# A change to a kernel

A Trainium2 kernel in raw Bass. Each change is traced through the code before it is run; then its result is given, and at the end why.

## The inputs

From the reference program:

~~~python
D_MODEL = 1024
BATCH = 1
SEQ = 256
DEPTH = 1
GRID_W = 64
CTX_LEN = 256
RET_HEADS = 4
RET_QK_DIM = 256
RET_V_DIM = 512
RET_QK_W = RET_HEADS * RET_QK_DIM
RET_V_W = RET_HEADS * RET_V_DIM
RET_CHUNK = 128
CONV_W = D_MODEL
CONV_K = 3
N_BRANCH = 2
N_GROUPS = 4
EXPERTS_PER_GROUP = 8
N_EXPERTS = N_GROUPS * EXPERTS_PER_GROUP
EXPERT_HIDDEN = 512
TOP_K_IN_GROUP = 2
ROPE_BASE = 10000.0
NORM_EPS = 1e-6
GN_EPS = 1e-5
OFF_Q = 0
OFF_K = OFF_Q + RET_QK_W
OFF_V = OFF_K + RET_QK_W
OFF_G = OFF_V + RET_V_W
OFF_CB = OFF_G + RET_V_W
OFF_CC = OFF_CB + CONV_W
OFF_CH = OFF_CC + CONV_W
OFF_GATE = OFF_CH + CONV_W
PROJ_W = OFF_GATE + N_BRANCH * D_MODEL
kernel_name = "hybrid_retention_shortconv_hmoe_dit"
_drawn_inputs = setup_inputs
def setup_inputs(seed: int = 0) -> dict:
    key = jax.random.key(seed)
    ks = jax.random.split(key, 24)
    nrm = jax.random.normal
    f32 = jnp.float32
    base_decay = -(5.0 + jnp.arange(RET_HEADS, dtype=f32)) * np.float32(np.log(2.0))
    return {
        'x': nrm(ks[0], (BATCH, SEQ, D_MODEL), f32),
        'c': nrm(ks[1], (BATCH, D_MODEL), f32),
        'ctx': nrm(ks[2], (BATCH, CTX_LEN, D_MODEL), f32),
        'c_ctx': nrm(ks[3], (D_MODEL,), f32),
        'w_mod': nrm(ks[4], (DEPTH, D_MODEL, 6 * D_MODEL), f32) * (0.5 * D_MODEL ** -0.5),
        'b_mod': nrm(ks[5], (DEPTH, 6 * D_MODEL), f32) * 0.02,
        'norm1_w': 1.0 + 0.02 * nrm(ks[6], (DEPTH, D_MODEL), f32),
        'norm2_w': 1.0 + 0.02 * nrm(ks[7], (DEPTH, D_MODEL), f32),
        'w_in': nrm(ks[8], (DEPTH, D_MODEL, PROJ_W), f32) * D_MODEL ** -0.5,
        'ret_log_decay': base_decay[None, None, :] + 0.1 * nrm(ks[9], (DEPTH, 2, RET_HEADS), f32),
        'ret_gn_w': 1.0 + 0.02 * nrm(ks[10], (DEPTH, RET_V_W), f32),
        'w_ret_o': nrm(ks[11], (DEPTH, RET_V_W, D_MODEL), f32) * RET_V_W ** -0.5,
        'conv_w': nrm(ks[12], (DEPTH, CONV_K, CONV_W), f32) * CONV_K ** -0.5,
        'w_conv_o': nrm(ks[13], (DEPTH, CONV_W, D_MODEL), f32) * CONV_W ** -0.5,
        'w_out': nrm(ks[14], (DEPTH, D_MODEL, D_MODEL), f32) * D_MODEL ** -0.5,
        'router_group_w': nrm(ks[15], (DEPTH, D_MODEL, N_GROUPS), f32) * D_MODEL ** -0.5,
        'router_group_b': 0.01 * nrm(ks[16], (DEPTH, N_GROUPS), f32),
        'router_expert_w': nrm(ks[17], (DEPTH, D_MODEL, N_EXPERTS), f32) * D_MODEL ** -0.5,
        'router_expert_b': 0.01 * nrm(ks[18], (DEPTH, N_EXPERTS), f32),
        'expert_w13': nrm(ks[19], (DEPTH, N_EXPERTS, D_MODEL, 2 * EXPERT_HIDDEN), f32) * D_MODEL ** -0.5,
        'expert_w2': nrm(ks[20], (DEPTH, N_EXPERTS, EXPERT_HIDDEN, D_MODEL), f32) * EXPERT_HIDDEN ** -0.5,
        'final_norm_w': 1.0 + 0.02 * nrm(ks[21], (D_MODEL,), f32),
    }
def setup_inputs(seed=0):
    import zlib
    import numpy as np
    out = dict(_drawn_inputs(seed))
    spreads = {}
    factors = {'norm1_w': 5.032,
     'norm2_w': 18.278,
     'ret_gn_w': 64.0,
     'router_group_b': 64.0,
     'router_expert_b': 64.0,
     'final_norm_w': 7.457}
    for name, (base, spread) in spreads.items():
        noise = np.random.default_rng([zlib.crc32(name.encode()), seed]).standard_normal(out[name].shape)
        drawn = base * np.exp(spread * noise) if base else spread * noise
        out[name] = jnp.asarray(drawn.astype(out[name].dtype))
    for name, factor in factors.items():
        out[name] = (out[name] * factor).astype(out[name].dtype)
    return out
~~~

## The kernel

This version passes the check below. Parts that the changes do not touch are left out, as marked.

~~~python
from contextlib import ExitStack
import numpy as np
import concourse.bass as bass
from concourse import mybir
F32 = mybir.dt.float32
F32R = mybir.dt.float32r
I32 = mybir.dt.int32
ACT = mybir.ActivationFunctionType
ALU = mybir.AluOpType
AX = mybir.AxisListType
P = 128
D = 1024
T = 256
GRID = 64
H = 4
QK = 256
DV = 512
KT = D // P
NE = 32
NG = 4
EPG = 8
HID = 512
CAP = 64
NORM_EPS = 1e-6
GN_EPS = 1e-5
BIG = 3.0e38
W_Q, W_K, W_V, W_G, W_CB, W_CC, W_CH, W_GATE = 0, 2, 4, 8, 12, 14, 16, 18
RAW = 3
HL = 2
HLB = 3
STEPS = ([("TV", 0), ("XT", 0), ("XT", 1), ("XT", 2)]
         + [(k, j) for j in range(4) for k in ("M", "MC")]
         + [("K", 0), ("Q", 0), ("V", 0), ("S", 0), ("G", 0), ("PV", 0), ("V", 1), ("M", 4), ("T", 0), ("RO", 0),
            ("M", 5), ("S", 1), ("G", 1), ("PV", 1), ("K", 1), ("M", 6), ("T", 1), ("RO", 1),
            ("M", 7), ("Q", 1), ("V", 2), ("S", 2), ("G", 2), ("PV", 2), ("V", 3), ("M", 8), ("T", 2), ("RO", 2),
            ("M", 9), ("S", 3), ("G", 3), ("PV", 3), ("CH", 0), ("M", 10), ("T", 3), ("RO", 3),
            ("CC", 0), ("CB", 0), ("CH", 1), ("CC", 1), ("CO", 0), ("CB", 1), ("GA", 0), ("CO", 1),
            ("GA", 1), ("GB", 0), ("M", 11), ("GB", 1), ("MB", 4), ("MB", 5), ("WO", 0), ("WO", 1),
            ("MA", 6), ("MA", 7), ("MB", 8), ("MB", 9), ("HT", 0), ("MA", 10), ("MA", 11), ("LG", 0), ("PS", 0)])
M_BANK = {4: 4, 5: 0, 6: 4, 7: 0, 8: 4, 9: 0, 10: 4}
CHUNKED = ("M", "K", "Q", "V", "G", "RO", "CH", "CC", "CB", "CO", "GA", "GB", "WO")
CHUNKS = [s for s in STEPS if s[0] in CHUNKED]
C0 = len(CHUNKS)
assert C0 % RAW == 0
ACT_KINDS = ("TV", "XT", "M", "K", "V", "S", "G", "PV", "T", "CH", "CB", "GA", "GB", "MA", "HT", "LG")
DVE_KINDS = ("TV", "XT", "MC", "MB", "K", "Q", "V", "S", "PV", "T", "RO", "CC", "CB", "CO", "GA", "GB",
             "WO", "HT", "LG", "PS")
def pe_count(step):
    return STEPS.index(step) + 1
def act_count(step):
    return sum(s[0] in ACT_KINDS for s in STEPS[:STEPS.index(step) + 1])
def dve_count(step):
    return sum(s[0] in DVE_KINDS for s in STEPS[:STEPS.index(step) + 1])
def block_kernel(nc, x, c, ctx_in, c_ctx, w_mod, b_mod, norm1_w, norm2_w, w_in, ret_log_decay, ret_gn_w,
# ... lines 55 to 57 left out
    with stack:
        def sem(name):
            return stack.enter_context(nc.semaphore(name))
        BASE = -(-nc.sbuf_base // 64) * 64
        def at(name, kib, shape, dt=F32):
            return nc.alloc_sbuf_tensor_at(name, shape, dt, offset=BASE + int(kib * 1024))
# ... lines 64 to 66 left out
        hxh = at("hxh", 112, [P, KT, T], F32R)
        hxl = at("hxl", 120, [P, KT, T], F32R)
        hch = at("hch", 128, [P, KT, T], F32R)
        hcl = at("hcl", 136, [P, KT, T], F32R)
# ... lines 71 to 83 left out
        yth = at("yth", 180, [P, 4, T], F32R)
        ytl = at("ytl", 184, [P, 4, T], F32R)
# ... lines 86 to 114 left out
        def small(name, shape, dt=F32):
            n = 1
            for s in shape[1:]:
                n *= s
            t = at(name, small_at[0], shape, dt)
            small_at[0] += -(-n * 4 // 32) * 32 / 1024
            return t
# ... lines 122 to 149 left out
        mask = at("mask", 175.5, [P, 2, NE])
        ps = stack.enter_context(nc.psum_tensor("ps", [P, 8, 512], F32))
        landed = [sem(f"landed{i}") for i in range(RAW)]
        hi_done, lo_done, chunk_done = sem("hi_done"), sem("lo_done"), sem("chunk_done")
        pe_step, act_step, dve_step = sem("pe_step"), sem("act_step"), sem("dve_step")
        act_chain, dve_chain = sem("act_chain"), sem("dve_chain")
        in_landed = {n: sem(f"in_{n}") for n in ("consts", "vecs", "x", "ctx", "decay", "xres", "norm2", "router", "finw")}
# ... lines 157 to 173 left out
        fin_ready = sem("fin_ready")
        def k_rows(w, rows=8):
            return w.rearrange("(k p) n -> p k n", p=P)
        w_in_v = k_rows(w_in[0])
# ... lines 178 to 182 left out
        w2_v = expert_w2[0].rearrange("e (k p) n -> e p k n", p=P)
        def wide(t):
            return t[:, :, :].rearrange("p (k a) n -> p k (a n)", a=2)
        def col512(v, j):
            return v[:, :, 512 * j:512 * (j + 1)]
        def chunk_source(kind, j):
            at_col = {"K": W_K, "Q": W_Q, "V": W_V, "G": W_G, "CB": W_CB, "CC": W_CC, "CH": W_CH,
                      "GA": W_GATE, "GB": W_GATE + 2}
            if kind == "M":
                return False, col512(w_mod_v, j)
            if kind == "WO":
                return False, col512(w_out_v, j)
            if kind == "RO":
                return True, w_ro_v[j]
            if kind == "CO":
                return True, w_co_v[j]
            return False, col512(w_in_v, at_col[kind] + j)
        class Chain:
            def __init__(self, eng, s):
                self.eng, self.s, self.n = eng, s, 0
            def link(self, ins):
                self.n += 1
                ins.then_inc(self.s, 1)
                self.eng.wait_ge(self.s, self.n)
        def split_hi(eng, raw_slot, lands, part_slot):
            eng.wait_ge(landed[raw_slot], lands)
            for half in range(2):
                k = slice(4 * half, 4 * half + 4)
                eng.activation(hi[part_slot][:, k, :], raw[raw_slot][:, k, :], ACT.Copy).then_inc(hi_done, 1)
        def split_lo(eng, j, raw_slot, part_slot):
            for half in range(2):
                k = slice(4 * half, 4 * half + 4)
                eng.wait_ge(hi_done, 2 * j + half + 1)
                eng.tensor_tensor(lo[part_slot][:, k, :], raw[raw_slot][:, k, :], hi[part_slot][:, k, :],
                                  ALU.subtract).then_inc(lo_done, 1)
        def mixer_slot_free(eng, j):
            if j >= HL:
                eng.wait_ge(pe_step, pe_count(CHUNKS[j - HL]))
        def mixer_hi(eng, j):
            mixer_slot_free(eng, j)
            split_hi(eng, j % RAW, 16 * (j // RAW + 1), j % HL)
        def mixer_lo(eng, j):
            mixer_slot_free(eng, j)
            split_lo(eng, j, j % RAW, j % HL)
        def first_half(i, s):
            return (i, 0) if isinstance(i, int) and i == 0 and s == 0 else (i, 3 * s - 1)
        def second_weights(i, s):
            return (i, 3 * s + 1)
        def number(r, place):
            return C0 + 3 * NE * r + 6 * place[0] + place[1]
        def lands_of(r, place):
            return 16 * (C0 // RAW + NE * r + 2 * place[0] + place[1] // RAW + 1)
        def expert_slot_free(eng, r, place):
            m = number(r, place) - C0
            if isinstance(m, int) and m < HLB:
                eng.wait_ge(pe_step, pe_count(CHUNKS[C0 - 2 + min(m, 1)]))
            else:
                eng.wait_ge(chunk_done, m - HLB + 1)
        def expert_hi(eng, r, place):
            expert_slot_free(eng, r, place)
            split_hi(eng, place[1] % RAW, lands_of(r, place), place[1] % HLB)
        def expert_lo(eng, r, place):
            expert_slot_free(eng, r, place)
            split_lo(eng, number(r, place), place[1] % RAW, place[1] % HLB)
        def nxt(place):
            return place[0], place[1] + 1
        block = stack.enter_context(nc.Block())
        @block.sync
        def _(sp):
            sp.dma_start(vrow[0:8, :], c[0].rearrange("(k p) -> k p", p=P)).then_inc(in_landed["vecs"], 16)
            sp.dma_start(vrow[8:16, :], c_ctx.rearrange("(k p) -> k p", p=P)).then_inc(in_landed["vecs"], 16)
            sp.dma_start(vrow[16:24, :], norm1_w[0].rearrange("(k p) -> k p", p=P)).then_inc(in_landed["vecs"], 16)
            sp.dma_start(vrow[24:40, :], ret_gn_w[0].rearrange("(k p) -> k p", p=P)).then_inc(in_landed["vecs"], 16)
            sp.dma_start(vrow[40:64, :], conv_w[0].rearrange("t (k p) -> (t k) p", p=P)).then_inc(in_landed["vecs"], 16)
            sp.dma_start(xtok[:, 0:2, :], x[0].rearrange("(b p) n -> p b n", p=P)).then_inc(in_landed["x"], 16)
            sp.dma_start(xtok[:, 2:4, :], ctx_in[0].rearrange("(b p) n -> p b n", p=P)).then_inc(in_landed["ctx"], 16)
            for j, (kind, n) in enumerate(CHUNKS):
                if j >= RAW:
                    sp.wait_ge(lo_done, 2 * (j - RAW) + 2)
                wide_chunk, src = chunk_source(kind, n)
                dst = wide(raw[j % RAW]) if wide_chunk else raw[j % RAW][:, :, :]
                sp.dma_start(dst, src).then_inc(landed[j % RAW], 16)
            def load(r, place, src):
                slot = place[1] % RAW
                sp.wait_ge(lo_done, 2 * number(r, place) - 2 * RAW + 2)
                wide_chunk = src.shape[1] == 4
                sp.dma_start(wide(raw[slot]) if wide_chunk else raw[slot][:, :, :], src).then_inc(landed[slot], 16)
            def one_round(r):
                def expert(i, s):
                    e = 2 * i + s
                    p13 = first_half(i, s)
                    load(r, p13, w13_v[e][:, :, 0:512])
                    load(r, nxt(p13), w13_v[e][:, :, 512:1024])
                    if not (isinstance(e, int) and e == 0):
                        load(r, second_weights(i, s), w2_v[e - 1])
                for s in range(2):
                    expert(0, s)
                with sp.Fori(1, NE // 2) as i:
                    for s in range(2):
                        expert(i, s)
                load(r, (NE // 2 - 1, 5), w2_v[NE - 1])
            one_round(0)
            sp.wait_ge(routed, 1)
            rounds = sp.value_load(rounds_i[0:1, 0:1], min_val=1, max_val=4)
            with sp.If(rounds > 1):
                with sp.Fori(1, rounds) as r:
                    one_round(r)
            for b in range(2):
                sp.wait_ge(fin_ready, b + 1)
                sp.dma_start(out[0, b * P:(b + 1) * P, :], hx2[:, b, :]).then_inc(out_done, 16)
            sp.wait_ge(out_done, 32)
        @block.gpsimd
        def _(pool):
            for n, (tile, shape) in enumerate(CONSTS):
                dst = {"ident": ident, "rope": rope, "dist": dist, "slot_no": slot_no, "ident2": ident2, "desc": desc}.get(tile)
                if dst is None:
                    continue
                lo_col = CONST_AT[tile]
                src = consts[:, lo_col:lo_col + shape]
                flat = dst[:] if len(dst.shape) == 2 else dst[:].rearrange(
                    "p a t -> p (a t)" if len(dst.shape) == 3 else "p a b t -> p (a b t)")
                pool.dma_start(flat, src).then_inc(in_landed["consts"], 16)
            pool.dma_start(selc[:, :], consts[0:5, CONST_AT["selc"]:CONST_AT["selc"] + 2]).then_inc(in_landed["consts"], 16)
            pool.dma_start(selm[:, :], consts[0:40, CONST_AT["selm"]:CONST_AT["selm"] + 8]).then_inc(biases_landed, 16)
            pool.dma_start(lgd[:, :], ret_log_decay[0].rearrange("d h -> (d h)").partition_broadcast(P))\
                .then_inc(in_landed["decay"], 16)
            pool.memset(eps[:, 0:1], NORM_EPS)
            pool.memset(eps[:, 1:2], GN_EPS).then_inc(made, 1)
            for j in range(4):
                if j >= 2:
                    pool.wait_ge(pe_step, pe_count(("MC", j - 2)))
                pool.dma_start(mrow[4:5, j % 2, :], b_mod[0:1, 512 * j:512 * (j + 1)]).then_inc(brow_landed[j % 2], 16)
            pool.wait_ge(pe_step, pe_count(("MC", 3)))
            pool.dma_start(mstack[32:40, :], b_mod[0, 2048:].rearrange("(r n) -> r n", n=512)).then_inc(biases_landed, 16)
            for j in range(4, 12):
                pool.wait_ge(act_step, act_count(("M", j)))
                pool.dma_start(mstack[4 * (j - 4):4 * (j - 3), :], mrow[0:4, 0, :]).then_inc(stacked, 16)
            pool.wait_ge(pe_step, pe_count(("GB", 1)))
            pool.dma_start(xres[:, :, :], x[0].rearrange("(b p) n -> p b n", p=P)).then_inc(in_landed["xres"], 16)
            pool.wait_ge(dve_step, dve_count(("GB", 1)))
            pool.wait_ge(act_step, act_count(("GB", 1)))
            pool.dma_start(norm2[:, :], norm2_w[0].partition_broadcast(P)).then_inc(in_landed["norm2"], 16)
            pool.dma_start(rw[:, :, 0:NG], router_group_w[0].rearrange("(k p) n -> p k n", p=P)).then_inc(in_landed["router"], 16)
            pool.dma_start(rw[:, :, NG:], router_expert_w[0].rearrange("(k p) n -> p k n", p=P)).then_inc(in_landed["router"], 16)
            pool.dma_start(rbias[:, 0:NG], router_group_b[0].partition_broadcast(P)).then_inc(in_landed["router"], 16)
            pool.dma_start(rbias[:, NG:], router_expert_b[0].partition_broadcast(P)).then_inc(in_landed["router"], 16)
            pool.dma_start(tri[:, :], consts[:, CONST_AT["tri"]:CONST_AT["tri"] + P]).then_inc(in_landed["router"], 16)
            pool.dma_start(ones[:, :], consts[:, CONST_AT["ones"]:CONST_AT["ones"] + P]).then_inc(in_landed["router"], 16)
            pool.memset(zrow[:, :], 0.0).then_inc(made, 1)
            pool.wait_ge(pe_step, pe_count(("MA", 11)))
            pool.dma_start(finw[:, :], final_norm_w.partition_broadcast(P)).then_inc(in_landed["finw"], 16)
        @block.tensor
        def _(pe):
            def after(act=None, dve=None):
                if act is not None:
                    pe.wait_ge(act_step, act_count(act))
                if dve is not None:
                    pe.wait_ge(dve_step, dve_count(dve))
            chunk_no = [0]
            def next_chunk():
                j = chunk_no[0]
                chunk_no[0] += 1
                pe.wait_ge(lo_done, 2 * j + 2)
                return hi[j % HL], lo[j % HL]
            def features_out(wh, wl, banks, operands, rows=8, tiles=4):
                for f in range(tiles):
                    col = slice(f * P, (f + 1) * P)
                    for o, (xh, xl, where) in enumerate(operands):
                        dst = banks(f, o)
                        for k in range(rows):
                            pe.matmul(dst, wh[:, k, col], xh[:, k, :], start=(k == 0), stop=False)
                            pe.matmul(dst, wh[:, k, col], xl[:, k, :], start=False, stop=False)
                            last = pe.matmul(dst, wl[:, k, col], xh[:, k, :], start=False, stop=(k == rows - 1))
                return last
            def tokens_out(dst, stat_h, stat_l, wh, wl):
                for k in range(8):
                    pe.matmul(dst, stat_h(k), wh[:, k, :], start=(k == 0), stop=False)
                    pe.matmul(dst, stat_l(k), wh[:, k, :], start=False, stop=False)
                    last = pe.matmul(dst, stat_h(k), wl[:, k, :], start=False, stop=(k == 7))
                return last
            def half_banks(first):
                return lambda f, o: ps[:, first + f // 2, T * (f % 2):T * (f % 2 + 1)]
            for step in STEPS:
# ... lines 366 to 380 left out
                elif kind == "M":
# ... lines 382 to 387 left out
                        7: (("K", 1), ("K", 1)), 8: (None, ("PV", 2)), 9: (("V", 3), None),
                        10: (None, ("PV", 3)), 11: (None, ("CO", 1))}.get(j, (("TV", 0), ("TV", 0)))
                    after(act=act_reader, dve=dve_reader)
                    for k in range(8):
                        pe.matmul(ps[0:4, bank, :], cs[:, k, :], wh[:, k, :], start=(k == 0), stop=False)
                        last = pe.matmul(ps[0:4, bank, :], cs[:, k, :], wl[:, k, :], start=False, stop=(k == 7))
                elif kind == "MC":
                    after(act=("M", j))
                    if j >= 1:
                        after(dve=("MC", j - 1))
# ... lines 398 to 410 left out
                elif kind == "K":
# ... lines 412 to 415 left out
                    else:
                        after(act=("M", 5), dve=("V", 1))
                    last = features_out(wh, wl, lambda f, o: ps[:, f, T * o:T * (o + 1)],
                                        [(hxh, hxl, 0), (hch, hcl, 1)])
                elif kind == "Q":
                    wh, wl = next_chunk()
                    if j == 1:
                        after(dve=("RO", 1))
                    last = features_out(wh, wl, half_banks(4), [(hxh, hxl, 0)])
                elif kind == "V":
                    wh, wl = next_chunk()
                    prev = {0: ("K", 0), 1: ("V", 0), 2: ("K", 1), 3: ("V", 2)}[j]
                    after(act=("M", 7) if j == 2 else prev, dve=prev)
                    for t in range(4):
                        sh, sl = (hxh, hxl) if t < 2 else (hch, hcl)
                        b = t % 2
                        last = tokens_out(ps[:, t, :], lambda k: sh[:, k, b * P:(b + 1) * P],
                                          lambda k: sl[:, k, b * P:(b + 1) * P], wh, wl)
                elif kind == "S":
                    after(act=("K", j // 2), dve=("Q", j // 2))
                    if j >= 1:
# ... lines 437 to 442 left out
                elif kind == "G":
                    wh, wl = next_chunk()
                    if j >= 1:
                        after(dve=("RO", j - 1))
                    last = features_out(wh, wl, half_banks(6), [(hxh, hxl, 0)])
                elif kind == "PV":
                    after(act=("V", j), dve=("S", j))
                    for b in range(2):
# ... lines 451 to 459 left out
                elif kind in ("RO", "CO"):
# ... lines 461 to 463 left out
                    else:
                        after(dve=("CB", j))
                        after(dve=("RO", 3) if j == 0 else ("CO", 0))
                    last = features_out(wide(wh), wide(wl), half_banks(4), [(yth, ytl, 0)], rows=4, tiles=8)
                elif kind in ("CH", "CC", "CB", "GA", "GB"):
                    wh, wl = next_chunk()
                    first, prev_act, prev_dve = {
# ... lines 471 to 475 left out
                    after(act=prev_act, dve=prev_dve)
                    if step == ("CH", 0):
                        after(act=("M", 9))
                    last = features_out(wh, wl, half_banks(first), [(hxh, hxl, 0)])
                elif kind == "WO":
                    wh, wl = next_chunk()
                    after(dve=("GB", 1))
                    after(act=("M", 11), dve=("CO", 1))
                    for b in range(2):
                        last = tokens_out(ps[:, 4 + 2 * j + b, :], lambda k: hch[:, k, b * P:(b + 1) * P],
                                          lambda k: hcl[:, k, b * P:(b + 1) * P], wh, wl)
                elif kind == "HT":
                    pe.wait_ge(hx2_ready, 1)
                    after(act=("MA", 7), dve=("MB", 9))
# ... lines 490 to 504 left out
                    pe.matmul(ps[:, 5, NE:2 * NE], ones[:, :], mask[:, 0, :], start=False, stop=True)
                    pe.matmul(ps[:, 5, 2 * NE:3 * NE], ones[:, :], mask[:, 0, :], start=True, stop=False)
                    last = pe.matmul(ps[:, 5, 2 * NE:3 * NE], ones[:, :], mask[:, 1, :], start=False, stop=True)
                last.then_inc(pe_step, 1)
            pe.wait_ge(made, 2)
            after(act=("MA", 11), dve=("PS", 0))
            for bank in range(4):
# ... lines 512 to 514 left out
                def gather(i):
                    pe.wait_ge(p_ready, g0 + i + 1)
                    for bank in range(2):
                        for k in range(4):
                            f = 4 * bank + k
                            for b in range(2):
                                last = pe.matmul(ps[:, 6 + bank, k * P:(k + 1) * P], hx2[:, b, f * P:(f + 1) * P],
                                                 pick[:, b, :], start=(b == 0), stop=(b == 1))
                        last.then_inc(g_full, 1)
# ... lines 524 to 545 left out
                def scatter(n, s):
                    pe.wait_ge(y_lo, 2 * n + 2)
                    pe.wait_ge(sel_ready, n + 1)
                    for b in range(2):
                        for half in range(2):
                            for part in (yh, yl):
                                last = pe.matmul(ps[:, 2 * b + half, :], sel[:, s, b * P:(b + 1) * P],
                                                 part[:, half, :], start=False, stop=False, skip_group_check=True)
                    last.then_inc(s_done, 1)
                def turn(n, s):
                    pe.wait_ge(hs_ready, 2 * n + 2)
                    for f in range(8):
                        last = pe.matmul(ps[:, 4, f * CAP:(f + 1) * CAP], hs[:, f // 4, (f % 4) * P:(f % 4 + 1) * P],
                                         ident2[:, :], start=True, stop=True)
                    last.then_inc(t_full, 1)
                    pe.wait_ge(pw_ready, n + 1)
                    for b in range(2):
                        last = pe.transpose(ps[:, 5, b * P:(b + 1) * P], pickw[:, s, b, :], ident[:, :])
                    last.then_inc(pt_full, 1)
# ... lines 565 to 612 left out
                    one_round(r)
        @block.scalar
        def _(act):
            pe_at = lambda step: act.wait_ge(pe_step, pe_count(step))
            dve_at = lambda step: act.wait_ge(dve_step, dve_count(step))
            steps_done = [0]
            ch = Chain(act, act_chain)
            def done(ins):
                ins.then_inc(act_step, 1)
                steps_done[0] += 1
                act.wait_ge(act_step, steps_done[0])
            act.wait_ge(made, 1)
            for t in range(4):
                act.wait_ge(in_landed["x" if t < 2 else "ctx"], 16)
                ch.link(act.activation(xnT[:, 0:2, :], xtok[:, t, :].rearrange("p (a n) -> p a n", a=2), ACT.Square,
                                       accum_out=stat[:, t:t + 1]))
            act.activation(stat[:, :], stat[:, :], ACT.Sqrt, scale=1.0 / D, bias=eps[:, 0:1]).then_inc(roots, 1)
            mixer_hi(act, 0)
            chunk = 0
            split = 1
            for step in STEPS:
                kind, j = step
                if kind in CHUNKED:
                    chunk += 1
                    if split < C0:
                        mixer_hi(act, split)
                        split += 1
                if kind == "TV":
                    dve_at(("TV", 0))
                    ch.link(act.activation(csilu[:, :], cols[:, 0:16], ACT.Silu))
# ... lines 643 to 727 left out
                def gathered_hi(i):
                    for bank in range(2):
                        act.wait_ge(g_full, 2 * (g0 + i) + bank + 1)
                        act.activation(xg[:, :, 4 * bank:4 * bank + 4, 0:CAP].rearrange("p s k c -> p k s c"),
                                       ps[:, 6 + bank, :].rearrange("p (k s c) -> p k s c", k=4, s=2),
                                       ACT.Copy).then_inc(x_hi, 1)
                def rows_hi(n, s, w2_place):
                    act.wait_ge(cw_ready, n + 1)
                    if not isinstance(n, int) or n > 0:
                        act.wait_ge(s_done, n)
                    for half in range(2):
                        if half == 0:
                            act.wait_ge(y_full, n + 1)
                        else:
                            act.wait_ge(chunk_done, number(r, w2_place) - C0 + 1)
                        act.activation(yh[:, half, :], ps[:, 6 + half, :], ACT.Copy, scale=cw[:, s:s + 1])\
                           .then_inc(y_hi, 1)
# ... lines 745 to 799 left out
                   .then_inc(roots, 1)
        @block.vector
        def _(dve):
            pe_at = lambda step: dve.wait_ge(pe_step, pe_count(step))
            act_at = lambda step: dve.wait_ge(act_step, act_count(step))
            steps_done = [0]
            ch = Chain(dve, dve_chain)
            L = ch.link
            V = dve
            def done(ins):
                ins.then_inc(dve_step, 1)
                steps_done[0] += 1
                dve.wait_ge(dve_step, steps_done[0])
            def quad(first):
                return ps[:, first:first + 2, :].rearrange("p a (b t) -> p (a b) t", b=2)
            V.wait_ge(roots, 1)
            L(V.reciprocal(stat[:, :], stat[:, :]))
            for t in range(4):
                V.tensor_scalar(xtok[:, t, :], xtok[:, t, :], stat[:, t:t + 1], None, ALU.mult).then_inc(xn_ready, 1)
            V.wait_ge(xn_ready, 4)
            mixer_lo(dve, 0)
            split = 1
            for step in STEPS:
                kind, j = step
                if kind in CHUNKED and split < C0:
                    mixer_lo(dve, split)
                    split += 1
                if kind == "TV":
                    pe_at(step)
                    done(V.tensor_copy(cols[:, :], ps[:, 5, 0:64]))
# ... lines 830 to 991 left out
                elif kind == "LG":
                    pe_at(step)
                    V.wait_ge(in_landed["router"], 96)
                    R = lambda a, b: rt[:, :, a:b]
                    B = lambda t, n: t.to_broadcast([P, 2, n])
# ... lines 997 to 999 left out
                    def top(values, n, m, key, at_key):
                        L(V.reduce_max(m, values, AX.X))
                        L(V.tensor_tensor(key, values, B(m, n), ALU.is_equal))
                        L(V.tensor_tensor(key, key, first_of[:, :, 0:n], ALU.mult))
                        L(V.reduce_max(at_key, key, AX.X))
                        L(V.tensor_tensor(key, key, B(at_key, n), ALU.is_equal))
# ... lines 1006 to 1047 left out
                def pick_pair(i):
                    if not isinstance(r, int) or not isinstance(i, int) or i > 0:
                        V.wait_ge(g_full, 2 * (g0 + i))
                    for s in range(2):
                        for b in range(2):
                            last = V.tensor_scalar(pick[:, b, CAP * s:CAP * (s + 1)], slot_no[:, 0:CAP],
                                                   posx[:, b, bass.ds(n0 + 2 * i + s, 1)], None, ALU.is_equal)
                    last.then_inc(p_ready, 1)
                def weigh(i, s):
                    n = n0 + 2 * i + s
                    if not isinstance(n, int) or n >= 2:
                        V.wait_ge(pt_full, n - 1)
                    for b in range(2):
                        last = V.tensor_scalar(pickw[:, s, b, :], slot_no[:, :], posx[:, b, bass.ds(n, 1)],
                                               combx[:, b, bass.ds(n, 1)], ALU.is_equal, ALU.mult)
                    last.then_inc(pw_ready, 1)
                def gathered_lo(i):
                    for bank in range(2):
                        V.wait_ge(x_hi, 2 * (g0 + i) + bank + 1)
                        k = slice(4 * bank, 4 * bank + 4)
                        V.tensor_tensor(xg[:, :, k, CAP:P].rearrange("p s k c -> p k s c"),
                                        ps[:, 6 + bank, :].rearrange("p (k s c) -> p k s c", k=4, s=2),
                                        xg[:, :, k, 0:CAP].rearrange("p s k c -> p k s c"), ALU.subtract).then_inc(x_lo, 1)
                def rows_lo(n, s):
                    for half in range(2):
                        V.wait_ge(y_hi, 2 * n + half + 1)
                        V.scalar_tensor_tensor(yl[:, half, :], ps[:, 6 + half, :], cw[:, s:s + 1], yh[:, half, :],
                                               ALU.mult, ALU.subtract).then_inc(y_lo, 1)
# ... lines 1076 to 1136 left out
CONSTS = [("ident", P), ("rope", 4 * T), ("dist", 2 * T), ("slot_no", P), ("ident2", CAP), ("desc", 8),
          ("tri", P), ("ones", P), ("selc", 2), ("selm", 8)]
CONST_AT = {}
for _name, _n in CONSTS:
    CONST_AT[_name] = sum(n for m, n in CONSTS[:len(CONST_AT)])
CONST_W = sum(n for _, n in CONSTS)
def constant_table():
    t = np.zeros((P, CONST_W), np.float32)
    def put(name, a):
        a = np.asarray(a, np.float32)
        a = a.reshape(a.shape[0], -1)
        t[:a.shape[0], CONST_AT[name]:CONST_AT[name] + a.shape[1]] = a
# ... lines 1149 to 1168 left out
_INS = ["x", "c", "ctx", "c_ctx", "w_mod", "b_mod", "norm1_w", "norm2_w", "w_in", "ret_log_decay", "ret_gn_w",
        "w_ret_o", "conv_w", "w_conv_o", "w_out", "router_group_w", "router_group_b", "router_expert_w",
        "router_expert_b", "expert_w13", "expert_w2", "final_norm_w"]
def kernel(**inputs):
# ... lines 1173 to 1176 left out
    for name in _INS + ["consts"]:
        a = constant_table() if name == "consts" else np.ascontiguousarray(inputs[name])
        arrays[f"in_{name}"] = a
        args.append(nc.dram_tensor(f"in_{name}", a.shape, mybir.dt.from_np(a.dtype), kind="ExternalInput").ap())
    out = nc.dram_tensor("out_0", (1, T, D), F32, kind="ExternalOutput").ap()
# ... lines 1182 to 1185 left out
~~~

## The check

Each version is built for the chip and then run in the instruction-level simulator with its race detector on. The run must end, and the outputs must be finite and agree with the reference within bounds. A version can fail by a data race, a semaphore race, a deadlock, NaN or inf, wrong values, a read of memory that it has not written, or a refusal by the build. The simulator fills memory that was never written with NaN and refuses most reads of bytes that still belong to an earlier tile. The race detector takes semaphore waits and drains, with what follows from them, as order. Queue order serves between TensorE's matmuls and transposes, except in the row-tile case below; on another engine it does not order a compute instruction's write after an earlier compute instruction's read, whatever the distance. It also counts as data races, when nothing orders them, two engines on one PSUM bank and 32-partition quadrant, reads included; two matmuls from different row tiles of one tiling mode into one bank and quadrant; and two Pool instructions in which different Q7 cores both read or both write the same 16 partitions, the cores being counted from each operand's start partition. A wait on an engine's compute instruction covers its earlier compute instructions. Most reads of SBUF or PSUM bytes last written under another tensor's name are refused, padding included.

## Change 1, to the kernel above

~~~diff
--- before.py
+++ after.py
@@ -26,14 +26,15 @@
 BIG = 3.0e38
 W_Q, W_K, W_V, W_G, W_CB, W_CC, W_CH, W_GATE = 0, 2, 4, 8, 12, 14, 16, 18
 RAW = 3
+AHEAD = 3
 HL = 2
 HLB = 3
 STEPS = ([("TV", 0), ("XT", 0), ("XT", 1), ("XT", 2)]
          + [(k, j) for j in range(4) for k in ("M", "MC")]
-         + [("K", 0), ("Q", 0), ("V", 0), ("S", 0), ("G", 0), ("PV", 0), ("V", 1), ("M", 4), ("T", 0), ("RO", 0),
-            ("M", 5), ("S", 1), ("G", 1), ("PV", 1), ("K", 1), ("M", 6), ("T", 1), ("RO", 1),
-            ("M", 7), ("Q", 1), ("V", 2), ("S", 2), ("G", 2), ("PV", 2), ("V", 3), ("M", 8), ("T", 2), ("RO", 2),
-            ("M", 9), ("S", 3), ("G", 3), ("PV", 3), ("CH", 0), ("M", 10), ("T", 3), ("RO", 3),
+         + [("K", 0), ("Q", 0), ("V", 0), ("S", 0), ("G", 0), ("PV", 0), ("V", 1), ("T", 0), ("M", 4), ("RO", 0),
+            ("M", 5), ("S", 1), ("G", 1), ("PV", 1), ("K", 1), ("T", 1), ("M", 6), ("RO", 1),
+            ("M", 7), ("Q", 1), ("V", 2), ("S", 2), ("G", 2), ("PV", 2), ("V", 3), ("T", 2), ("M", 8), ("RO", 2),
+            ("M", 9), ("S", 3), ("G", 3), ("PV", 3), ("CH", 0), ("T", 3), ("M", 10), ("RO", 3),
             ("CC", 0), ("CB", 0), ("CH", 1), ("CC", 1), ("CO", 0), ("CB", 1), ("GA", 0), ("CO", 1),
             ("GA", 1), ("GB", 0), ("M", 11), ("GB", 1), ("MB", 4), ("MB", 5), ("WO", 0), ("WO", 1),
             ("MA", 6), ("MA", 7), ("MB", 8), ("MB", 9), ("HT", 0), ("MA", 10), ("MA", 11), ("LG", 0), ("PS", 0)])
@@ -150,7 +151,7 @@
         mask = at("mask", 175.5, [P, 2, NE])
         ps = stack.enter_context(nc.psum_tensor("ps", [P, 8, 512], F32))
         landed = [sem(f"landed{i}") for i in range(RAW)]
-        hi_done, lo_done, chunk_done = sem("hi_done"), sem("lo_done"), sem("chunk_done")
+        hi_done, lo_done, half_used, chunk_done = sem("hi_done"), sem("lo_done"), sem("half_used"), sem("chunk_done")
         pe_step, act_step, dve_step = sem("pe_step"), sem("act_step"), sem("dve_step")
         act_chain, dve_chain = sem("act_chain"), sem("dve_chain")
         in_landed = {n: sem(f"in_{n}") for n in ("consts", "vecs", "x", "ctx", "decay", "xres", "norm2", "router", "finw")}
@@ -204,26 +205,34 @@
                 self.n += 1
                 ins.then_inc(self.s, 1)
                 self.eng.wait_ge(self.s, self.n)
-        def split_hi(eng, raw_slot, lands, part_slot):
+        def split_hi(eng, raw_slot, lands, part_slot, halves=(0, 1)):
             eng.wait_ge(landed[raw_slot], lands)
-            for half in range(2):
+            for half in halves:
                 k = slice(4 * half, 4 * half + 4)
                 eng.activation(hi[part_slot][:, k, :], raw[raw_slot][:, k, :], ACT.Copy).then_inc(hi_done, 1)
-        def split_lo(eng, j, raw_slot, part_slot):
-            for half in range(2):
+        def split_lo(eng, j, raw_slot, part_slot, halves=(0, 1)):
+            for half in halves:
                 k = slice(4 * half, 4 * half + 4)
                 eng.wait_ge(hi_done, 2 * j + half + 1)
                 eng.tensor_tensor(lo[part_slot][:, k, :], raw[raw_slot][:, k, :], hi[part_slot][:, k, :],
                                   ALU.subtract).then_inc(lo_done, 1)
-        def mixer_slot_free(eng, j):
-            if j >= HL:
-                eng.wait_ge(pe_step, pe_count(CHUNKS[j - HL]))
-        def mixer_hi(eng, j):
-            mixer_slot_free(eng, j)
-            split_hi(eng, j % RAW, 16 * (j // RAW + 1), j % HL)
-        def mixer_lo(eng, j):
-            mixer_slot_free(eng, j)
-            split_lo(eng, j, j % RAW, j % HL)
+        class MixerSplits:
+            def __init__(self, eng, is_hi):
+                self.eng, self.is_hi, self.half, self.chunk = eng, is_hi, 0, 0
+            def up_to(self, count):
+                while self.half < min(count, 2 * C0):
+                    j, half = self.half // 2, self.half % 2
+                    if j >= HL:
+                        self.eng.wait_ge(half_used, 2 * (j - HL) + half + 1)
+                    if self.is_hi:
+                        split_hi(self.eng, j % RAW, 16 * (j // RAW + 1), j % HL, (half,))
+                    else:
+                        split_lo(self.eng, j, j % RAW, j % HL, (half,))
+                    self.half += 1
+            def step(self, kind):
+                if kind in CHUNKED:
+                    self.chunk += 1
+                    self.up_to(2 * self.chunk + AHEAD)
         def first_half(i, s):
             return (i, 0) if isinstance(i, int) and i == 0 and s == 0 else (i, 3 * s - 1)
         def second_weights(i, s):
@@ -340,26 +349,40 @@
                     pe.wait_ge(dve_step, dve_count(dve))
             chunk_no = [0]
             def next_chunk():
-                j = chunk_no[0]
                 chunk_no[0] += 1
-                pe.wait_ge(lo_done, 2 * j + 2)
+                j = chunk_no[0] - 1
                 return hi[j % HL], lo[j % HL]
+            def rows_of(rows):
+                for k in range(rows):
+                    if k % (rows // 2) == 0:
+                        pe.wait_ge(lo_done, 2 * chunk_no[0] - 1 + k // (rows // 2))
+                    yield k
+            def half_end(last, k, rows):
+                if (k + 1) % (rows // 2) == 0:
+                    last.then_inc(half_used, 1)
             def features_out(wh, wl, banks, operands, rows=8, tiles=4):
-                for f in range(tiles):
-                    col = slice(f * P, (f + 1) * P)
-                    for o, (xh, xl, where) in enumerate(operands):
-                        dst = banks(f, o)
-                        for k in range(rows):
-                            pe.matmul(dst, wh[:, k, col], xh[:, k, :], start=(k == 0), stop=False)
-                            pe.matmul(dst, wh[:, k, col], xl[:, k, :], start=False, stop=False)
-                            last = pe.matmul(dst, wl[:, k, col], xh[:, k, :], start=False, stop=(k == rows - 1))
-                return last
-            def tokens_out(dst, stat_h, stat_l, wh, wl):
-                for k in range(8):
-                    pe.matmul(dst, stat_h(k), wh[:, k, :], start=(k == 0), stop=False)
-                    pe.matmul(dst, stat_l(k), wh[:, k, :], start=False, stop=False)
-                    last = pe.matmul(dst, stat_h(k), wl[:, k, :], start=False, stop=(k == 7))
-                return last
+                for k in rows_of(rows):
+                    for f in range(tiles):
+                        col = slice(f * P, (f + 1) * P)
+                        for o, (xh, xl) in enumerate(operands):
+                            dst = banks(f, o)
+                            clears = k == 0 and (o == 0 if len(operands) == 2 else f % 2 == 0)
+                            end = k == rows - 1
+                            pe.matmul(dst, wh[:, k, col], xh[:, k, :], start=clears, stop=False, skip_group_check=True)
+                            pe.matmul(dst, wh[:, k, col], xl[:, k, :], start=False, stop=False, skip_group_check=True)
+                            last = pe.matmul(dst, wl[:, k, col], xh[:, k, :], start=False, stop=end, skip_group_check=True)
+                    half_end(last, k, rows)
+                return pe.nop()
+            def tokens_out(outs, wh, wl):
+                for k in rows_of(8):
+                    for dst, stat_h, stat_l in outs:
+                        pe.matmul(dst, stat_h(k), wh[:, k, :], start=(k == 0), stop=False)
+                        pe.matmul(dst, stat_l(k), wh[:, k, :], start=False, stop=False)
+                        last = pe.matmul(dst, stat_h(k), wl[:, k, :], start=False, stop=(k == 7))
+                    half_end(last, k, 8)
+                return pe.nop()
+            def token_block(dst, parts, b):
+                return (dst, lambda k: parts[0][:, k, b * P:(b + 1) * P], lambda k: parts[1][:, k, b * P:(b + 1) * P])
             def half_banks(first):
                 return lambda f, o: ps[:, first + f // 2, T * (f % 2):T * (f % 2 + 1)]
             for step in STEPS:
@@ -388,9 +411,11 @@
                         7: (("K", 1), ("K", 1)), 8: (None, ("PV", 2)), 9: (("V", 3), None),
                         10: (None, ("PV", 3)), 11: (None, ("CO", 1))}.get(j, (("TV", 0), ("TV", 0)))
                     after(act=act_reader, dve=dve_reader)
-                    for k in range(8):
+                    for k in rows_of(8):
                         pe.matmul(ps[0:4, bank, :], cs[:, k, :], wh[:, k, :], start=(k == 0), stop=False)
                         last = pe.matmul(ps[0:4, bank, :], cs[:, k, :], wl[:, k, :], start=False, stop=(k == 7))
+                        half_end(last, k, 8)
+                    last = pe.nop()
                 elif kind == "MC":
                     after(act=("M", j))
                     if j >= 1:
@@ -416,21 +441,18 @@
                     else:
                         after(act=("M", 5), dve=("V", 1))
                     last = features_out(wh, wl, lambda f, o: ps[:, f, T * o:T * (o + 1)],
-                                        [(hxh, hxl, 0), (hch, hcl, 1)])
+                                        [(hxh, hxl), (hch, hcl)])
                 elif kind == "Q":
                     wh, wl = next_chunk()
                     if j == 1:
                         after(dve=("RO", 1))
-                    last = features_out(wh, wl, half_banks(4), [(hxh, hxl, 0)])
+                    last = features_out(wh, wl, half_banks(4), [(hxh, hxl)])
                 elif kind == "V":
                     wh, wl = next_chunk()
                     prev = {0: ("K", 0), 1: ("V", 0), 2: ("K", 1), 3: ("V", 2)}[j]
                     after(act=("M", 7) if j == 2 else prev, dve=prev)
-                    for t in range(4):
-                        sh, sl = (hxh, hxl) if t < 2 else (hch, hcl)
-                        b = t % 2
-                        last = tokens_out(ps[:, t, :], lambda k: sh[:, k, b * P:(b + 1) * P],
-                                          lambda k: sl[:, k, b * P:(b + 1) * P], wh, wl)
+                    last = tokens_out([token_block(ps[:, t, :], (hxh, hxl) if t < 2 else (hch, hcl), t % 2)
+                                       for t in range(4)], wh, wl)
                 elif kind == "S":
                     after(act=("K", j // 2), dve=("Q", j // 2))
                     if j >= 1:
@@ -444,7 +466,7 @@
                     wh, wl = next_chunk()
                     if j >= 1:
                         after(dve=("RO", j - 1))
-                    last = features_out(wh, wl, half_banks(6), [(hxh, hxl, 0)])
+                    last = features_out(wh, wl, half_banks(6), [(hxh, hxl)])
                 elif kind == "PV":
                     after(act=("V", j), dve=("S", j))
                     for b in range(2):
@@ -464,7 +486,7 @@
                     else:
                         after(dve=("CB", j))
                         after(dve=("RO", 3) if j == 0 else ("CO", 0))
-                    last = features_out(wide(wh), wide(wl), half_banks(4), [(yth, ytl, 0)], rows=4, tiles=8)
+                    last = features_out(wide(wh), wide(wl), half_banks(4), [(yth, ytl)], rows=4, tiles=8)
                 elif kind in ("CH", "CC", "CB", "GA", "GB"):
                     wh, wl = next_chunk()
                     first, prev_act, prev_dve = {
@@ -476,14 +498,12 @@
                     after(act=prev_act, dve=prev_dve)
                     if step == ("CH", 0):
                         after(act=("M", 9))
-                    last = features_out(wh, wl, half_banks(first), [(hxh, hxl, 0)])
+                    last = features_out(wh, wl, half_banks(first), [(hxh, hxl)])
                 elif kind == "WO":
                     wh, wl = next_chunk()
                     after(dve=("GB", 1))
                     after(act=("M", 11), dve=("CO", 1))
-                    for b in range(2):
-                        last = tokens_out(ps[:, 4 + 2 * j + b, :], lambda k: hch[:, k, b * P:(b + 1) * P],
-                                          lambda k: hcl[:, k, b * P:(b + 1) * P], wh, wl)
+                    last = tokens_out([token_block(ps[:, 4 + 2 * j + b, :], (hch, hcl), b) for b in range(2)], wh, wl)
                 elif kind == "HT":
                     pe.wait_ge(hx2_ready, 1)
                     after(act=("MA", 7), dve=("MB", 9))
@@ -627,16 +647,11 @@
                 ch.link(act.activation(xnT[:, 0:2, :], xtok[:, t, :].rearrange("p (a n) -> p a n", a=2), ACT.Square,
                                        accum_out=stat[:, t:t + 1]))
             act.activation(stat[:, :], stat[:, :], ACT.Sqrt, scale=1.0 / D, bias=eps[:, 0:1]).then_inc(roots, 1)
-            mixer_hi(act, 0)
-            chunk = 0
-            split = 1
+            splits = MixerSplits(act, True)
+            splits.up_to(3)
             for step in STEPS:
                 kind, j = step
-                if kind in CHUNKED:
-                    chunk += 1
-                    if split < C0:
-                        mixer_hi(act, split)
-                        split += 1
+                splits.step(kind)
                 if kind == "TV":
                     dve_at(("TV", 0))
                     ch.link(act.activation(csilu[:, :], cols[:, 0:16], ACT.Silu))
@@ -817,13 +832,11 @@
             for t in range(4):
                 V.tensor_scalar(xtok[:, t, :], xtok[:, t, :], stat[:, t:t + 1], None, ALU.mult).then_inc(xn_ready, 1)
             V.wait_ge(xn_ready, 4)
-            mixer_lo(dve, 0)
-            split = 1
+            splits = MixerSplits(dve, False)
+            splits.up_to(3)
             for step in STEPS:
                 kind, j = step
-                if kind in CHUNKED and split < C0:
-                    mixer_lo(dve, split)
-                    split += 1
+                splits.step(kind)
                 if kind == "TV":
                     pe_at(step)
                     done(V.tensor_copy(cols[:, :], ps[:, 5, 0:64]))
~~~

### Trace

1. Hunks in order.
 - `AHEAD = 3` is added. In STEPS each T moves before its M: T0/M4, T1/M6, T2/M8, T3/M10. `pe_count`, `act_count` and `dve_count` follow the new list.
 - A new semaphore `half_used` is added.
 - `split_hi` and `split_lo` take `halves`. `MixerSplits` replaces `mixer_slot_free`, `mixer_hi` and `mixer_lo`, touching hi/lo slots, `hi_done`, `lo_done` and `half_used`.
 - `next_chunk` loses its wait. `rows_of` waits per half, and `half_end` increments `half_used`.
 - `features_out` puts k outermost with new start flags, and `tokens_out` takes a list. Both return `pe.nop()`.
 - M uses `rows_of`, `half_end` and a nop. The K, Q, V, G, RO/CO, CH-family and WO calls are adapted.
 - ACT and DVE loops use `splits.up_to(3)` and `splits.step(kind)`.

2. Do the half counts line up? For chunk j, `chunk_no[0]` is j+1, so `rows_of(8)` waits `lo_done >= 2j+1` at k=0 and 2j+2 at k=4. For chunk 0 these are 1 and 2; for chunk 10 they are 21 and 22. `split_lo` increments once per half in order, and its `hi_done` wait is 2j+half+1. For RO/CO, rows=4 and the wait points are k=0 and k=2. `wide` uses "(k a)" with a=2, so wide rows 0 and 1 are original rows 0 to 3. The halves match.

3. Are hi/lo slots overwritten early? Half h of chunk j waits `half_used >= 2*(j-2)+h+1`. Chunk 2 half 0 waits 1, which chunk 0's last matmul at k=3 supplies; half 1 waits 2. That increment sits on a matmul, and matmuls complete in order. With k outermost, no later f or o tile rereads the first half. `.then_inc(half_used, 1)` under `half_end` closes this. The raw slots keep the SP wait `lo_done >= 2*(j-RAW)+2`.

4. Can the lookahead deadlock? At chunk c ACT and DVE split to count 2(c+1)+3, so the last half is 2c+4, chunk c+2 half 0, needing `half_used >= 2c+1`, meaning PE's first half of chunk c. PE there needs only earlier steps, which ACT and DVE have completed in list order. At c=0 `up_to(3)` has made halves 0 to 2, then 3 and 4: half 3 is free, half 4 waits 1. At c=9 (M4) the last half is 22, waiting 19. At the end `min(count, 2 * C0)` stops it, and every half is issued, so the expert counters continue from 2*C0. No cycle shows.

5. Do the interleaved groups lose partial sums? The Trainium skill's PSUM page says a clearing matmul clears bits over the whole bank in written quadrants. K: `ps[:, f, T*o:...]`, clear only at k=0, o=0; o=1 finds clear bits and overwrites. Half banks: f=0 and 1 share bank first, clear at f=0; f=2 and 3 share the next. RO with tiles=8 covers banks 4 to 7, clearing at f=0,2,4,6. The clear precedes the sibling's first matmul each time. In `tokens_out` each dst is a full bank. Values hold. The lambdas take b through `token_block` arguments, so no late binding.

6. What does `pe_step` now mean? Chunk steps end in `return pe.nop()` followed by `last.then_inc(pe_step, 1)`. Readers such as `pe_at` and `expert_slot_free` rely on it for matmul completion. The same PSUM page warns that a nop is a sequencer instruction whose increment can fire while the preceding matmul is in flight. For K0, the last matmul has only `half_used`, and no printed line makes a PSUM reader wait on that. On the chip this leaves the last matmul's write to bank 3 unordered with its readers. Whether the check's rule that a wait covers earlier instructions applies to this nop is not settled by the code, so this is a real but not certain finding.

7. What did the STEPS move remove? M_BANK gives M4, M6, M8 and M10 bank 4. ACT empties it at its M step (`pool.wait_ge(act_step, act_count(("M", j)))` before reading mrow confirms that ACT produces mrow). RO writes `half_banks(4)` with eight tiles, hence banks 4 to 7, starting in bank 4 at f=0. Formerly the order was M4, T0, RO0, so any wait on ACT's T0 covered its M4 read. Now it is T0, M4, RO0, and `act_count(("T",0))` is one below `act_count(("M",4))`. A T wait no longer orders ACT's read of bank 4 before RO0's write.

8. Does another wait cover it? RO0 is chunk 10: M0-3 are 0-3, K0 4, Q0 5, V0 6, G0 7, V1 8, M4 9. Its halves are 20 and 21. ACT makes half 20 at V1 (count 21) and half 21 at the M4 step (count 23), both before ACT's M4 evacuation. So `lo_done >= 21` and 22 say nothing about that read. The RO branch's own wait is left out; the diff does not alter it, and it was written for the old order. PE's queue order puts M4 before RO0 but does not order ACT's read.

9. The converse: does M4 overwrite T0's output? M8 waits for DVE PV2 and M10 for DVE PV3, both now followed by T2 and T3 before the M. If T's bank is 4, those waits do not cover T's readers. T's bank is in left-out lines, so this remains open. The same move repeats for heads 1 to 3.

10. Other places: M5 in bank 0 and its users keep their order. `CH,0` still has `after(act=("M", 9))`. WO waits M11 explicitly. PE reading hch/hcl is unchanged. The nop adds no operand, so no legality issue appears.

11. Weighing: arithmetic, slots and accumulate flags hold. Two weaknesses remain: a bank 4 handover that the M/T swap strips of its order unless RO waits for M itself, and completion signalled by a nop. The former would be met at RO0; the latter earlier, if the detector counts it. The forecast is a data race, with doubt because the RO and T lines are left out.

Verdict before the run: it fails with a data race (chance of passing: 36 in 100).

### Result

The version failed with a semaphore race.

~~~text
SemaphoreRace: PE (I-599) increments semaphore 107:pe_step from 4 to 5 and is not ordered after Activation (I-5649)'s wait for it >= 3, which can be met by PE (I-568) (incremented it to 3) and also by this update: on hardware the wait may pass after either.
~~~

## Trying a fix

Step 6 found this fault: `pe_step` reaches 5 at `("M", 0)`, so I-599 is that step's `pe.nop()`, and I-568 carries `("XT", 1)` to 3. Nothing holds the nop behind I-568, so I-5649's wait for 3 may count it. A repair needs completing matmuls as signals for every chunk step.

~~~diff
--- before.py
+++ after.py
@@ -223,6 +223,8 @@
                 while self.half < min(count, 2 * C0):
                     j, half = self.half // 2, self.half % 2
-                    if j >= HL:
-                        self.eng.wait_ge(half_used, 2 * (j - HL) + half + 1)
+                    if j >= HL and half == 0:
+                        self.eng.wait_ge(half_used, j - HL + 1)
+                    elif j >= HL:
+                        self.eng.wait_ge(pe_step, pe_count(CHUNKS[j - HL]))
                     if self.is_hi:
                         split_hi(self.eng, j % RAW, 16 * (j // RAW + 1), j % HL, (half,))
@@ -359,5 +361,5 @@
                     yield k
             def half_end(last, k, rows):
-                if (k + 1) % (rows // 2) == 0:
+                if k + 1 == rows // 2:
                     last.then_inc(half_used, 1)
             def features_out(wh, wl, banks, operands, rows=8, tiles=4):
@@ -373,5 +375,5 @@
                             last = pe.matmul(dst, wl[:, k, col], xh[:, k, :], start=False, stop=end, skip_group_check=True)
                     half_end(last, k, rows)
-                return pe.nop()
+                return last
             def tokens_out(outs, wh, wl):
                 for k in rows_of(8):
@@ -381,5 +383,5 @@
                         last = pe.matmul(dst, stat_h(k), wl[:, k, :], start=False, stop=(k == 7))
                     half_end(last, k, 8)
-                return pe.nop()
+                return last
             def token_block(dst, parts, b):
                 return (dst, lambda k: parts[0][:, k, b * P:(b + 1) * P], lambda k: parts[1][:, k, b * P:(b + 1) * P])
@@ -416,5 +418,4 @@
                         last = pe.matmul(ps[0:4, bank, :], cs[:, k, :], wl[:, k, :], start=False, stop=(k == 7))
                         half_end(last, k, 8)
-                    last = pe.nop()
                 elif kind == "MC":
                     after(act=("M", j))
~~~

Each chunk's last matmul now raises `pe_step`, and only its first half raises `half_used`, once per chunk: half 0 of chunk j waits for j - 1, half 1 for chunk j - 2's step. No matmul carries two increments, and the lookahead waits for the same matmuls as before, so no new cycle arises. The main risk is the bank 4 handover of steps 7 to 9, which may now show as a data race if left-out waits do not cover it. Chance of passing: 57 in 100.

The patched version deadlocked.

~~~text
DeadlockException: Deadlock detected!
simulate(): machine quiescent with 5 timeline(s) still parked — deadlock:
  Core 0: PE waits for DVE, DVE waits for PE.
  The program has branches, so an instruction said to be still to come may never run.
  Core 0: PE is stuck at I-691 (EventSemaphore, just before kernel.py:373): hx_lo (Sem129) is 0 and must be >= 2. DVE I-6791 (TensorTensor, kernel.py:886) would add 1, but comes 14 instructions after I-6775, where DVE is stuck; 1 more instruction would add to it.
  Core 0: DVE is stuck at I-6775 (EventSemaphore, just before kernel.py:217): half_used (Sem105) is 4 and must be >= 5. PE I-787 (Matmult, kernel.py:375) would add 1, but comes 96 instructions after I-691, where PE is stuck; 37 more instructions would add to it.
[cut]
~~~

### A second try, on top of the first

The first fault is gone; a deadlock that it hid now shows, in a count the first try left alone. K0 is chunk 4, so at its step `up_to(2 * 5 + 3)` ends with half 12, chunk 6 half 0, which waits for K0's first half: `half_used` 5, earlier written 9. PE cannot begin K0 until `hx_lo` is 2, and DVE raises that only after I-6775. Step 4 missed such own-step work. The extra half must follow the step's work on either engine, so it moves to the next step's entry. Dropping only K0's extra half would assume that no left-out branch does likewise. Separately, `("RO", j)` gets the wait for ACT's `("M", 4 + 2 * j)` that step 7 found likely missing after `AHEAD`'s companion reordering of STEPS.

~~~diff
--- before.py
+++ after.py
@@ -233,7 +233,8 @@
                     self.half += 1
             def step(self, kind):
+                self.up_to(2 * self.chunk + AHEAD)
                 if kind in CHUNKED:
                     self.chunk += 1
-                    self.up_to(2 * self.chunk + AHEAD)
+                    self.up_to(2 * self.chunk + AHEAD - 1)
         def first_half(i, s):
             return (i, 0) if isinstance(i, int) and i == 0 and s == 0 else (i, 3 * s - 1)
@@ -488,4 +489,6 @@
                         after(dve=("CB", j))
                         after(dve=("RO", 3) if j == 0 else ("CO", 0))
+                    if kind == "RO":
+                        after(act=("M", 4 + 2 * j))
                     last = features_out(wide(wh), wide(wl), half_banks(4), [(yth, ytl)], rows=4, tiles=8)
                 elif kind in ("CH", "CC", "CB", "GA", "GB"):
~~~

At K0 the splits now stop at half 11, which waits only for chunk 3, so DVE reaches its `hx_lo` work. Half 12 follows at Q0's entry, when K0's own work is issued; every other chunk obeys the same arithmetic, and `min(count, 2 * C0)` still ends it. RO's wait names an earlier ACT step and adds no cycle. The open risk is a left-out T bank that the moved M overwrites, or a reader's wait fitted to the old order. Chance of passing: 62 in 100.

The patched version passed the check.

The run confirms that both reported faults are gone in the check; the patched version was not run on a chip. Matmuls again signal chunk steps, which cures the nop. The first try's "needs" was too strict: by the Trainium skill's PSUM page, an increment on a drain would also signal completion. Only K0 is shown to deadlock, yet the extra half is deferred everywhere, more order than shown necessary. Between adjacent chunk steps that lookahead is lost; half-chunk handover stays. RO's wait guessed at left-out lines, and no run tested it alone. No other nop is printed.

## Why change 1 failed

The deciding rule is the order of counts: an increment that a wait did not count, but that could meet it in place of a counted one, is safe only if ordered after the wait or after the counted increments. By the Trainium skill's PSUM page, a nop's increment follows dispatch of earlier work, not its completion, so it had neither order. A chip would be exposed too: a reader could pass before XT's or M0's PSUM writes land (not run). Before the change `last` was the matmul. The second fault's rule: splits ahead of a step's own work may wait only for matmuls that do not need that work.

The trace in hindsight. Step 6 reached the right kind of instruction and cited the right rule, then asked only whether the chunk step's own readers were protected, with K0 as its one example. It left the nop as "not certain" and step 11 filed it as a data race. It never asked what an early increment does to other waits on the shared counter `pe_step`. Counting STEPS up to ("M", 0) would have shown a nop's increment following completion increments that earlier waits count. "A wait covers earlier instructions" could not rescue this, since the semaphore's own count becomes ambiguous.

Step 4 said that PE "needs only earlier steps". The second run refuted it for K0: PE needed `hx_lo`, which DVE would raise after the split that waited for K0. The check on a lookahead has to include work that an engine does inside the step before PE can start.

Steps 7 and 8 raised bank 4 between M and RO after the reorder. No message reports bank 4, and the patched version adds the wait, so the runs do not settle whether the left-out RO lines already covered it. Step 11 nevertheless ranked it beside the nop.

To carry over. When a change moves a semaphore increment from a matmul to a `nop`, count every wait on that semaphore, earlier thresholds included. The nop can increment before earlier matmuls complete, so it may meet a wait meant for another step. When work is moved ahead of a step, check also what that step's own code must produce before the awaited matmul can start.
